# A change to a kernel

A Trainium2 kernel in raw Bass. Each change is traced through the code before it is run; then its result is given, and at the end why.

## The inputs

From the reference program:

~~~python
D_MODEL = 1024
BATCH = 1
SEQ = 256
DEPTH = 2
GRID_W = 64
ROPE_THETA = 10000.0
Q_BLOCK = 128
EPS = 1e-6
PLE_DIM = 256
MLA_HEADS = 8
MLA_Q_LORA = 256
MLA_KV_LORA = 128
MLA_NOPE = 64
MLA_ROPE = 32
MLA_V = 64
GLA_HEADS = 4
GLA_DK = 64
GLA_DV = 128
GLA_GATE_RANK = 16
GLA_GATE_NORM = 16.0
GLA_CHUNK = 64
GQA_HEADS = 16
GQA_KV_HEADS = 4
GQA_HEAD_DIM = 64
N_EXPERTS = 16
EC_CAPACITY_FACTOR = 2
EXPERT_FF = 1024
D_MIX = MLA_HEADS * MLA_V + GLA_HEADS * GLA_DV
EVEN_SPLITS = (MLA_Q_LORA, MLA_KV_LORA, MLA_ROPE,
               GLA_HEADS * GLA_DK, GLA_HEADS * GLA_DK, GLA_HEADS * GLA_DV,
               2 * GLA_GATE_RANK, GLA_HEADS * GLA_DV)
ODD_SPLITS = (GQA_HEADS * GQA_HEAD_DIM, GQA_KV_HEADS * GQA_HEAD_DIM, GQA_KV_HEADS * GQA_HEAD_DIM)
N_EVEN = (DEPTH + 1) // 2
N_ODD = DEPTH // 2
DEEPNORM_ALPHA = (2.0 * DEPTH) ** 0.25
DEEPNORM_BETA = (8.0 * DEPTH) ** -0.25
HEAD_DIM = 64
RET_HEADS = (3 * D_MODEL // 8) // HEAD_DIM
RET_CHUNK = 256
MOBA_TOPK = 3
def setup_inputs(seed=0):
    out = dict(first_inputs(seed))
    for name, value in second_inputs(seed + 1).items():
        if name != "x":
            out[name + "_2"] = value
    return out
def setup_inputs(seed=0):
    import zlib
    import numpy as np
    out = dict(_drawn_inputs(seed))
    spreads = {}
    factors = {'mla_q_norm': 8.0,
     'mla_kv_norm': 8.0,
     'gla_gate_w_fwd': 3.378,
     'gla_gate_b_fwd': 6.922,
     'gla_gate_w_bwd': 3.218,
     'gla_gate_b_bwd': 6.989,
     'gla_norm': 8.0,
     'gqa_q_norm': 8.0,
     'gqa_k_norm': 8.0,
     'ple_gate_b': 8.0,
     'ffn1_norm_2': 3.975,
     'conv_b_2': 2.946,
     'conv_ln_g_2': 28.35,
     'conv_ln_b_2': 26.001,
     'ffn2_norm_2': 5.069,
     'final_norm_2': 7.46,
     'mix_norm_2': 3.729}
    for name, (base, spread) in spreads.items():
        noise = np.random.default_rng([zlib.crc32(name.encode()), seed]).standard_normal(out[name].shape)
        drawn = base * np.exp(spread * noise) if base else spread * noise
        out[name] = __import__('jax').numpy.asarray(drawn.astype(out[name].dtype))
    for name, factor in factors.items():
        out[name] = (out[name] * factor).astype(out[name].dtype)
    return out
~~~

## The kernel

This version passes the check below. Parts that the changes do not touch are left out, as marked.

~~~python
import concourse.bass as bass
import concourse.mybir as mybir
import numpy as np
from concourse.alu_op_type import AluOpType as ALU
F32 = mybir.dt.float32
BF16 = mybir.dt.bfloat16
I32 = mybir.dt.int32
F32R = mybir.dt.float32r
ACT = mybir.ActivationFunctionType
AX = mybir.AxisListType.X
P = 128
SEQ = 256
TILES = SEQ // P
D = 1024
DC = D // P
DEPTH = 2
EPS = 1e-6
ALPHA = (2.0 * DEPTH) ** 0.25
BANK = 512
Q_LORA, KV_LORA, ROPE_A = 256, 128, 32
MLA_HEADS, NOPE, V_DIM = 8, 64, 64
MLA_QK = NOPE + ROPE_A
GLA_HEADS, DK, DV, RANK, CHUNK = 4, 64, 128, 16, 64
N_CHUNKS = SEQ // CHUNK
GLA_WIDTH = GLA_HEADS * DK
GATE_NORM = 16.0
# ... lines 27 to 35 left out
GQA_HEADS, KV_HEADS, HD = 16, 4, 64
# ... lines 37 to 41 left out
RET_HEADS, MOBA_HEADS, CONV_W, KERNEL = 6, 6, 256, 31
RW, MW = RET_HEADS * HD, MOBA_HEADS * HD
# ... lines 44 to 81 left out
        self.sem = nc.alloc_semaphore(name)
        self.base = 0
    def at(self, n):
        return self.base + n
    def advance(self, n):
        self.base += n
class Chain:
    def __init__(self, nc, name):
        self.sem = nc.alloc_semaphore(name)
# ... lines 91 to 103 left out
    def add(self, loads, index, n_loads=1):
# ... lines 105 to 108 left out
    def take(self, n):
        self.taken += n
        return self.taken - n
# ... lines 112 to 114 left out
        for dst, src in self.units[u][0](self.slot(u), index):
            sp.dma_start(dst, src).then_inc(self.arrived[u % WEIGHT_SLOTS], 16)
    def issue(self, sp):
        for u in range(self.issued, min(self.taken + WEIGHT_SLOTS, len(self.units))):
            if u >= WEIGHT_SLOTS:
                sp.wait_ge(self.used, u - WEIGHT_SLOTS + 1)
            self.load(sp, u, self.units[u][1])
            self.issued = u + 1
# ... lines 123 to 169 left out
    for layer in range(DEPTH):
# ... lines 171 to 179 left out
    for layer in range(DEPTH):
# ... lines 181 to 184 left out
def build_program(nc, t, out):
# ... lines 186 to 194 left out
    ln_params = sb("ln_params", 2, D)
    ident = sb("ident", P)
    chunk_masks = sb("chunk_masks", 4, P)
    rope_mla = sb("rope_mla", TILES, 2, ROPE_A // 2)
# ... lines 199 to 204 left out
    norm_cols = sb("norm_cols", DC)
    routers = sb("routers", DEPTH, DC, EXPERTS)
    stat = sb("stat", 128)
# ... lines 208 to 213 left out
    x_hi, x_lo = over("x_hi", "x_cols", 0, DC, SEQ), over("x_lo", "mix_cols", 0, DC, SEQ)
# ... lines 215 to 227 left out
    ps = nc.alloc_psum_tensor("psum", [P, 8, BANK], F32)
    signals = {}
    def signal(name):
        if name not in signals:
            signals[name] = Signal(nc, name)
        return signals[name]
    dve_chain, act_chain, pool_chain = (Chain(nc, n) for n in ("dve_chain", "act_chain", "pool_chain"))
    stream = WeightStream(nc, ring)
# ... lines 236 to 240 left out
    class Arena:
        def __init__(self, at=0):
            self.at = at
        def take(self, *dims):
            n = int(np.prod(dims))
            assert self.at + n <= arena_size, (self.at, n)
            flat = arena[:, self.at:self.at + n]
            self.at += n
            if len(dims) == 1:
                return flat
            names = "abcd"[:len(dims)]
            spec = f"p ({' '.join(names)}) -> p {' '.join(names)}"
            return flat.rearrange(spec, **dict(zip(names[1:], dims[1:])))
    def load_params(sp, *pairs):
        for dst, src in pairs:
            sp.dma_start(dst, src, allow_slow_non_contiguous=True).then_inc(params.sem, 16)
# ... lines 257 to 259 left out
    def params_ready(engine):
        engine.wait_ge(params.sem, params_count[0])
    def spread(row):
        return row.partition_broadcast(P) if len(row.shape) == 1 else row.broadcast_to([P, row.shape[-1]])
    with nc.Block() as block:
        @block.sync
# ... lines 266 to 271 stand in the diff
                (rope_mla[:, :, :, :], t["c_rope_mla"].rearrange("(a p) k f -> p a k f", p=P)),
                (rope_gqa[:, :, :, :], t["c_rope_gqa"].rearrange("(a p) k f -> p a k f", p=P)),
# ... lines 274 to 280 stand in the diff
        @block.gpsimd
        def _(pool):
# ... lines 283 to 298 stand in the diff
            if gain is not None:
                params_ready(act)
            for b in range(DC // 2):
                act.wait_ge(turned.sem, turned.at(b + 1))
                if gain is None:
                    last = act.copy(high[:, 2 * b:2 * b + 2, :], ps[:, b, :].rearrange("p (c q) -> p c q", c=2))
                else:
                    for c in (2 * b, 2 * b + 1):
                        last = act.activation(high[:, c, :], ps[:, b, c % 2 * SEQ:c % 2 * SEQ + SEQ], ACT.Copy,
                                              scale=gain[:, c:c + 1])
                last.then_inc(kept.sem, 1)
        def keep_low(dve):
            for b in range(DC // 2):
# ... lines 312 to 314 left out
                if gain is None:
                    dve.tensor_tensor(low[:, both, :], bank, high[:, both, :].bitcast(F32), ALU.subtract)
                else:
                    for c in (2 * b, 2 * b + 1):
                        dve.scalar_tensor_tensor(out=low[:, c, :], in0=ps[:, b, c % 2 * SEQ:c % 2 * SEQ + SEQ],
# ... lines 320 to 324 left out
    def to_columns(src, high, low, ahead, first_params=(), more_params=()):
        turn, keep_high, keep_low = column_steps(src, high, low)
        with nc.Block() as block:
            @block.sync
            def _(sp):
                load_params(sp, *first_params)
                stream.issue(sp)
                load_params(sp, *more_params)
            @block.tensor
            def _(pe):
                turn(pe)
            @block.scalar
            def _(act):
                keep_high(act)
                ahead.first_high(act)
            @block.vector
            def _(dve):
                keep_low(dve)
                ahead.first_low(dve)
        close_columns()
    class PartedProducts:
        def __init__(self, first, n, x_high, x_low, banks, parts=w_parts, freed=None,
                     x_made=None):
# ... lines 348 to 358 left out
        def part_high(self, act, i, half):
# ... lines 360 to 362 left out
            if k >= 2:
                act.wait_ge(self.done.sem, self.done.at(k - 1))
            src = self.raw(i, half)
            act.copy(self.w_hi[:, half, 0:src.shape[-1]], src).then_inc(self.high.sem, 1)
        def part_low(self, dve, i, half):
            src = self.raw(i, half)
            dve.wait_ge(self.high.sem, self.high.at(2 * i + half + 1))
            dve.tensor_tensor(self.w_lo[:, half, 0:src.shape[-1]], src, self.w_hi[:, half, 0:src.shape[-1]].bitcast(F32),
                              ALU.subtract).then_inc(self.low.sem if half == 0 else stream.used, 1)
# ... lines 372 to 375 left out
        def products(self, pe, i, only=None):
            width = self.width(i)
            for half in (range(2) if only is None else (only,)):
                high, low = (w[:, half, 0:DC // 2 * width].rearrange("p (c n) -> p c n", c=DC // 2) for w in
                             (self.w_hi, self.w_lo))
                for w_part, x_parts in ((high, (self.x_high, self.x_low)), (low, (self.x_high,))):
                    if w_part is high:
                        pe.wait_ge(self.high.sem, self.high.at(2 * i + half + 1))
                        if self.x_made is not None and i == 0:
                            pe.wait_ge(self.x_made.sem, self.x_made.at(half + 1))
                    elif half == 0:
                        pe.wait_ge(self.low.sem, self.low.at(i + 1))
# ... lines 388 to 400 left out
                last.then_inc(self.done.sem, 1)
        def wait(self, engine, i):
            engine.wait_ge(self.done.sem, self.done.at(2 * i + 2))
# ... lines 404 to 406 left out
        return PartedProducts(stream.taken, n, x_hi, x_lo, banks, freed=signal("projection_kept"))
    def project(job, dst, leading=0, extra=None, activated=None):
# ... lines 409 to 414 left out
            def _(sp):
                stream.issue(sp)
            @block.tensor
            def _(pe):
                for k in range(2 * units):
                    job.products(pe, k // 2, k % 2)
                    extra.get("tensor", nothing)(pe, k)
# ... lines 422 to 443 left out
            def _(dve):
                for k in range(2 * units):
                    if k > 1:
                        job.part_low(dve, k // 2, k % 2)
                    extra.get("vector", nothing)(dve, k)
            if "gpsimd" in extra:
                @block.gpsimd
                def _(pool):
                    extra["gpsimd"](pool)
        job.close()
        freed.advance(units * TILES)
    def inverse_root(pool, dst, sums, count):
        n = dst.shape[-1]
        pool_chain.link(pool, pool.tensor_scalar(dst, sums, 1.0 / count, EPS, ALU.mult, ALU.add))
        return pool.tensor_tensor(dst, dst, half_power[:, 0:n], ALU.pow)
    def rotate(engine, first, second, cos, sin, scratch, chain=dve_chain):
# ... lines 460 to 463 left out
        chain.link(engine, engine.tensor_tensor(sc, second, cos, ALU.mult))
        engine.tensor_tensor(first, fc, ss, ALU.subtract)
# ... lines 466 to 472 stand in the diff
        dve.wait_ge(wanted.sem, wanted.at(1))
        dve.wait_ge(got.sem, got.at(1))
        dve_chain.link(dve, dve.tensor_scalar(y[:, 0, :], y[:, 0, :], stats[:, 0, 12:13], stats[:, 0, 14:15],
                                              ALU.subtract, ALU.mult))
        for a in range(TILES):
# ... lines 478 to 484 stand in the diff
        pool_chain.link(pool, pool.tensor_scalar(root, stats[:, :, 13:14], 1.0, EPS, ALU.mult, ALU.add))
        pool_chain.link(pool, pool.tensor_tensor(root, root, half_power[:, 0:TILES].rearrange(
            "p (a u) -> p a u", u=1), ALU.pow))
        pool_chain.link(pool, pool.tensor_tensor(stats[:, :, 15:16], root, stats[:, :, 12:13], ALU.mult))
        pool.tensor_scalar(stats[:, :, 15:16], stats[:, :, 15:16], -1.0, None, ALU.mult).then_inc(got.sem, 1)
    def layer_norm_centre(act, y, stats, got, centred):
        act.wait_ge(got.sem, got.at(1))
        act.activation(y[:, 1, :], y[:, 1, :], ACT.Identity, scale=stats[:, 1, 14:15],
                       bias=stats[:, 1, 15:16]).then_inc(centred.sem, 1)
    def mix_products(job):
# ... lines 495 to 497 left out
        def dve_side(dve):
            for k in range(4):
                if k < 2:
                    chunks = slice(4 * k, 4 * k + 4)
                    dve_chain.link(dve, dve.tensor_copy(x_hi[:, chunks, :], mix_cols[:, chunks, :]))
                    dve.tensor_tensor(mix_lo[:, chunks, :], mix_cols[:, chunks, :], x_hi[:, chunks, :].bitcast(F32),
                                      ALU.subtract).then_inc(job.x_made.sem, 1)
                job.part_low(dve, k // 2, k % 2)
        return act_side, dve_side
    def mix_out_norm():
        wanted, got, centred = (signal(s) for s in ("root_wanted", "root_ready", "tile_centred"))
        job = PartedProducts(stream.take(2), D, x_hi, mix_lo, range(4), x_made=signal("mix_parts_made"))
        act_side, dve_side = mix_products(job)
        y = Arena().take(TILES, D)
        stats = stat[:, 0:32].rearrange("p (a k) -> p a k", a=TILES)
        with nc.Block() as block:
            @block.sync
            def _(sp):
                stream.issue(sp)
            @block.tensor
            def _(pe):
                job.products(pe, 0), job.products(pe, 1)
            @block.scalar
            def _(act):
                act_side(act)
                layer_norm_centre(act, y, stats, got, centred)
            @block.vector
            def _(dve):
                dve_side(dve)
                params_ready(dve)
                for h in range(2):
                    job.wait(dve, h)
                    cols = slice(h * BANK, (h + 1) * BANK)
# ... lines 531 to 539 left out
            def _(pool):
                layer_norm_root(pool, stats, wanted, got)
        job.close()
        job.x_made.advance(2), wanted.advance(1), got.advance(1), centred.advance(1)
    def attention(heads, q_of, k_of, v_of, mix_head, scale, masked, mem, beside=None):
# ... lines 545 to 548 left out
        scores, norm, turned, kept, summed, stored = (signal(s) for s in (
# ... lines 550 to 556 left out
        with nc.Block() as block:
            @block.sync
            def _(sp):
                stream.issue(sp)
            @block.tensor
            def _(pe):
# ... lines 563 to 569 left out
                def turn(h):
# ... lines 571 to 578 left out
                def sum_values(h):
                    pe.wait_ge(kept.sem, kept.at(h + 1))
                    if h >= 4:
                        pe.wait_ge(stored.sem, stored.at(h // 2 - 1))
# ... lines 583 to 669 left out
                def _(pool):
                    beside.gpsimd(pool)
# ... lines 672 to 675 left out
    def even_mixer():
# ... lines 677 to 681 left out
        job = projection(EVEN_IN)
        to_columns(x, x_hi, x_lo, job, more_params=load)
# ... lines 684 to 700 left out
        sums = stat[:, 0:4]
        roots = stat[:, 4:8]
        unit = stream.take(1)
        squared, rooted, scaled, turned, taken, ready, kept, k_made, qk_made, freed = (signal(s) for s in (
# ... lines 705 to 709 left out
        with nc.Block() as block:
            @block.sync
            def _(sp):
                sp.wait_ge(cleared.sem, cleared.at(1))
                load_params(sp, (gate_w[0:RANK, 0:GLA_WIDTH], t["gla_gate_w_fwd"][0]),
                            (gate_w[RANK:2 * RANK, GLA_WIDTH:], t["gla_gate_w_bwd"][0]),
                            (gate_w[2 * RANK:2 * RANK + 1, 0:GLA_WIDTH], t["gla_gate_b_fwd"]),
                            (gate_w[2 * RANK:2 * RANK + 1, GLA_WIDTH:], t["gla_gate_b_bwd"]),
                            (gla_gain, spread(t["gla_norm"][0])))
                stream.issue(sp)
            @block.scalar
            def _(act):
                for a in range(TILES):
                    act.activation(latent[:, a, 0:Q_LORA], h[:, a, O_CQ:O_CQ + Q_LORA], ACT.Square,
                                   accum_out=sums[:, a:a + 1])
                    last = act.activation(latent[:, a, Q_LORA:], h[:, a, O_CKV:O_CKV + KV_LORA], ACT.Square,
                                          accum_out=sums[:, 2 + a:3 + a])
                last.then_inc(squared.sem, 1)
                act.wait_ge(rooted.sem, rooted.at(1))
                act.wait_ge(squared.sem, squared.at(1))
                for a in range(TILES):
                    act.activation(latent[:, a, 0:Q_LORA], h[:, a, O_CQ:O_CQ + Q_LORA], ACT.Copy,
                                   scale=roots[:, a:a + 1])
                    last = act.activation(latent[:, a, Q_LORA:], h[:, a, O_CKV:O_CKV + KV_LORA], ACT.Copy,
                                          scale=roots[:, 2 + a:3 + a])
                last.then_inc(scaled.sem, 1)
                params_ready(act)
                for c in range(3):
                    act.wait_ge(turned.sem, turned.at(c + 1))
                    last = act.activation(latent_cols[:, c, :], ps[:, c, 0:SEQ], ACT.Copy,
                                          scale=norm_cols[:, c:c + 1])
# ... lines 741 to 744 left out
                for a in range(TILES):
                    if a == 0:
                        act.wait_ge(ready.sem, ready.at(1))
# ... lines 748 to 757 left out
                for g in range(MLA_HEADS):
                    act.wait_ge(turned.sem, turned.at(3 + g + 1))
                    dst = (q_cols if g < 4 else k_cols)[0:MLA_QK, 2 * (g % 4):2 * (g % 4) + 2, :]
                    act.copy(dst, ps[0:MLA_QK, g, :].rearrange("p (h q) -> p h q", h=2))
            @block.gpsimd
            def _(pool):
                pool.memset(gate_w, 0.0).then_inc(cleared.sem, 1)
                pool.wait_ge(cleared.sem, cleared.at(1))
                pool_chain.link(pool, pool.memset(lr_cols[2 * RANK:2 * RANK + 1, :], 1.0))
                pool.wait_ge(squared.sem, squared.at(1))
                inverse_root(pool, roots[:, 0:2], sums[:, 0:2], Q_LORA)
                inverse_root(pool, roots[:, 2:4], sums[:, 2:4], KV_LORA).then_inc(rooted.sem, 1)
            @block.tensor
            def _(pe):
# ... lines 772 to 775 left out
                pe.wait_ge(scaled.sem, scaled.at(1))
# ... lines 777 to 793 left out
                for a in range(TILES):
# ... lines 795 to 803 left out
                    last.then_inc(ready.sem if a == 0 else stream.used, 1)
                pe.wait_ge(qk_made.sem, qk_made.at(1))
                for g in range(MLA_HEADS):
                    src = q if g < 4 else k
                    for i in range(4):
                        hd, a = 2 * (g % 4) + i // 2, i % 2
                        last = pe.transpose(ps[0:MLA_QK, g, i * P:(i + 1) * P], src[:, a, hd, :], ident[:, :])
                    last.then_inc(turned.sem, 1)
            @block.vector
            def _(dve):
                half = ROPE_A // 2
                kpe = h[:, :, O_KPE:O_KPE + ROPE_A]
                small = [scratch[:, i, 0:TILES * half].rearrange("p (a f) -> p a f", a=TILES) for i in range(4)]
                dve.wait_ge(lr_turned.sem, lr_turned.at(1))
                dve.tensor_copy(lr_cols[0:2 * RANK, :], ps[0:2 * RANK, 7, 0:SEQ]).then_inc(lr_kept.sem, 1)
                dve_chain.link(dve, rotate(dve, kpe[:, :, 0:half], kpe[:, :, half:], rope_mla[:, :, 0, :],
                                           rope_mla[:, :, 1, :], small))
                for a in range(TILES):
                    dve.tensor_copy(k[:, a, :, NOPE:], kpe[:, a, :].rearrange("p (u r) -> p u r", u=1)
                                    .broadcast_to([P, MLA_HEADS, ROPE_A]))
# ... lines 824 to 826 left out
                dve.scalar_tensor_tensor(out=soft, in0=log_a, scalar=-2.0, in1=logits, op0=ALU.mult,
                                         op1=ALU.add).then_inc(logits_taken.sem, 1)
# ... lines 829 to 848 left out
    def gla(h, base, log_a, gain):
# ... lines 850 to 861 left out
        sums, roots = stat[:, 0:8], stat[:, 8:16]
        turned, taken, cums, exps, scaled, tails = (signal(s) for s in (
            "columns_turned", "columns_taken", "decays_summed", "decay_factors", "columns_decayed",
            "decayed_keys"))
        silus, gains, ups, states, atts, masked, outs, squares, rooted, normed, mixed = (signal(s) for s in (
            "gates_activated", "gates_scaled", "updates_ready", "states_ready", "chunk_scores", "chunk_scores_masked",
            "chunk_outputs", "squares_summed", "root_ready", "outputs_normed", "outputs_turned"))
        updates = [(d, pr, hh, n) for par in (1, 0) for d in range(2) for pr in range(pairs) for hh in range(2)
                   for n in range(par, N_CHUNKS, 2) if n != (N_CHUNKS - 1 if d == 0 else 0)]
        with nc.Block() as block:
            @block.sync
            def _(sp):
                stream.issue(sp)
            @block.tensor
            def _(pe):
# ... lines 877 to 894 left out
                for d in range(2):
                    pe.wait_ge(scaled.sem, scaled.at(d + 1))
# ... lines 897 to 917 left out
                for a in range(TILES):
                    for hd in range(GLA_HEADS):
                        pr, hh = hd // 2, hd % 2
                        bank = 4 + 2 * a + hh
                        cols = slice(pr * DV, (pr + 1) * DV)
# ... lines 923 to 934 left out
                pe.wait_ge(normed.sem, normed.at(1))
# ... lines 936 to 968 left out
            def _(pool):
                pool.wait_ge(squares.sem, squares.at(1))
                inverse_root(pool, roots, sums, DV).then_inc(rooted.sem, 1)
# ... lines 972 to 1031 left out
        job = projection(ODD_IN)
        to_columns(x, x_hi, x_lo, job, more_params=[(gains[:, 0, :], spread(t["gqa_q_norm"][0])),
                                               (gains[:, 1, :], spread(t["gqa_k_norm"][0])),
                                               (ln_params[:, 0, :], spread(t["ln1_g"][1])),
                                               (ln_params[:, 1, :], spread(t["ln1_b"][1]))])
# ... lines 1037 to 1041 left out
        squares = mem.take(TILES * most * HD)
# ... lines 1043 to 1045 left out
        squared, summed, rooted, doubled, turned = (signal(s) for s in (
            "squares_made", "squares_summed", "root_ready", "k_heads_doubled", "columns_turned"))
# ... lines 1048 to 1095 left out
        project(job, h, extra={"scalar": heads_on_scalar, "vector": heads_on_vector, "gpsimd": heads_on_gpsimd})
        with nc.Block() as block:
            @block.sync
            def _(sp):
                stream.issue(sp)
            @block.scalar
            def _(act):
                square_heads(act, 2)
                for b in range((GQA_HEADS // 2 + KV_HEADS) // 2):
                    act.wait_ge(turned.sem, turned.at(b + 1))
                    dst = q_cols[:, 2 * b:2 * b + 2, :] if b < GQA_HEADS // 4 else \
                        k_cols[:, 2 * b - GQA_HEADS // 2:2 * b - GQA_HEADS // 2 + 2, :]
                    act.copy(dst, ps[:, b, :].rearrange("p (c q) -> p c q", c=2))
            @block.vector
            def _(dve):
                sum_heads(dve, 2)
                rotate_heads(dve, 2)
                for a in range(TILES):
                    last = dve.tensor_copy(k_twice[:, a], heads_of(2, h)[:, a].rearrange("p h (u d) -> p h u d", u=1)
                                           .broadcast_to([P, KV_HEADS, 2, HD]))
                last.then_inc(doubled.sem, 1)
            @block.gpsimd
            def _(pool):
                root_heads(pool, 2)
            @block.tensor
            def _(pe):
                for b in range((GQA_HEADS // 2 + KV_HEADS) // 2):
                    if b == GQA_HEADS // 4:
                        pe.wait_ge(doubled.sem, doubled.at(1))
                    for i in range(2):
                        c = 2 * b + i
                        for a in range(TILES):
                            src = h[:, a, c * P:(c + 1) * P] if c < GQA_HEADS // 2 else \
                                k_twice[:, a, c - GQA_HEADS // 2].rearrange("p u d -> p (u d)")
                            last = pe.transpose(ps[:, b, i * SEQ + a * P:i * SEQ + (a + 1) * P], src, ident[:, :])
                    last.then_inc(turned.sem, 1)
# ... lines 1132 to 1174 left out
    def experts(layer):
# ... lines 1176 to 1179 left out
        rest = mem.take(TILES, D)
# ... lines 1181 to 1205 left out
        job = PartedProducts(stream.taken, D, gate_hi, gate_lo, range(4, 8), gate_w_parts)
# ... lines 1207 to 1235 left out
        with nc.Block() as block:
            @block.sync
            def _(sp):
                stream.issue(sp)
# ... lines 1240 to 1325 left out
            def _(dve):
# ... lines 1327 to 1374 left out
                for h in range(2):
                    for a in range(TILES):
                        cols = slice(h * BANK, (h + 1) * BANK)
                        dve.tensor_tensor(rest[:, a, cols], bias[:, cols], ps[:, 4 + 2 * h + a, :],
                                          ALU.add).then_inc(biased.sem, 1)
# ... lines 1380 to 1389 left out
            def _(pool):
                pool.memset(ones, 1.0).then_inc(ones_made.sem, 1)
# ... lines 1392 to 1405 left out
        with nc.Block() as block:
            @block.sync
            def _(sp):
                if tables:
                    tables.load(sp)
                with sp.Fori(0, EXPERTS - 1) as e:
                    for k in range(6):
                        sp.wait_ge(used, e * 6 + (first + k + 1))
                        stream.load(sp, first + k, e + 1)
                stream.issued = first + 6 * EXPERTS
                stream.issue(sp)
# ... lines 1417 to 1455 left out
            def _(act):
                if tables:
                    tables.sines(act)
                with act.Fori(0, EXPERTS) as e:
                    act.wait_ge(used, e * 6 + (first + 2))
                    act.activation(silu_g, ps[:, 4, 0:QW], ACT.Silu).then_inc(silued.sem, 1)
                    act.wait_ge(h_turned.sem, e + h_turned.at(1))
                    act.copy(hc, ps[:, 4, 0:2 * P].rearrange("p (i q) -> p i q", i=2)).then_inc(h_kept.sem, 1)
                    act.wait_ge(used, e * 6 + (first + 5))
                    act.copy(partial[:, 0:BANK], ps[:, 6, :]).then_inc(part_0.sem, 1)
            @block.vector
            def _(dve):
                for a in range(TILES):
                    dve.scalar_tensor_tensor(out=rest[:, a, :], in0=x[:, a, :], scalar=ALPHA, in1=rest[:, a, :],
                                             op0=ALU.mult, op1=ALU.add)
                if tables:
                    tables.reduce_angles(dve)
                with dve.Fori(0, EXPERTS) as e:
                    dve.wait_ge(silued.sem, e + silued.at(1))
                    dve.wait_ge(used, e * 6 + (first + 4))
                    dve.tensor_tensor(hidden, silu_g, ps[:, 5, 0:QW], ALU.mult).then_inc(hid.sem, 1)
                    dve.wait_ge(used, e * 6 + (first + 6))
                    dve.tensor_copy(partial[:, BANK:], ps[:, 7, :]).then_inc(part_1.sem, 1)
            @block.gpsimd
            def _(pool):
                with pool.Fori(0, EXPERTS) as e:
                    pool.wait_ge(used, e * 6 + (first - 2))
                    pool.tensor_copy(tokens_now.rearrange("p c (u s) -> p c u s", u=1),
                                     picked_cols[:, :, bass.ds(e, 1), :]).then_inc(token_set.sem, 1)
                    pool.wait_ge(used, e * 6 + (first + 1))
                    pool.tensor_copy(back_now.rearrange("p (u q) -> p u q", u=1),
                                     spread_back[:, bass.ds(e, 1), :]).then_inc(back_set.sem, 1)
        for s in (token_set, back_set, silued, hid, h_turned, h_kept, part_0, part_1):
            s.advance(EXPERTS)
# ... lines 1490 to 1495 stand in the diff
            def _(sp):
                stream.issue(sp)
            @block.vector
            def _(dve):
                params_ready(dve)
                for h in range(2):
                    for a in range(TILES):
                        cols = slice(h * BANK, (h + 1) * BANK)
                        last = dve.tensor_tensor(rest[:, a, cols], rest[:, a, cols], ps[:, 2 * h + a, :], ALU.add)
                dve_chain.link(dve, last)
                for h in range(2):
# ... lines 1507 to 1526 stand in the diff
                load_params(sp, (norm_cols[:, :], gain_row.rearrange("(c p) -> p c", p=P)), *more_params)
                stream.issue(sp)
            @block.tensor
            def _(pe):
# ... lines 1531 to 1555 stand in the diff
        silu_g = mem.take(2, SEQ)
        hidden = mem.take(2, SEQ)
# ... lines 1558 to 1563 stand in the diff
        body = WEIGHT_SLOTS
        trips = (steps_total - 4) // body
        assert trips * body == steps_total - 4
# ... lines 1567 to 1571 left out
        def down_weights(k):
            return stream.slot(first + k // 2 * 2 + 1)[:, k % 2 * D:(k % 2 + 1) * D]
# ... lines 1574 to 1597 left out
        with nc.Block() as block:
            @block.sync
            def _(sp):
                def reload(u, r):
                    sp.wait_ge(used, r * WEIGHT_SLOTS + (u - WEIGHT_SLOTS + 1))
                    for dst, src in stream.units[u][0](stream.slot(u), r * (WEIGHT_SLOTS // 2 * FG) + stream.units[u][1]):
                        sp.dma_start(dst, src).then_inc(stream.arrived[u % WEIGHT_SLOTS], 16)
                loads = (2 * F_GROUPS - WEIGHT_SLOTS) // WEIGHT_SLOTS
                with sp.Fori(0, loads) as r:
                    for k in range(WEIGHT_SLOTS):
                        reload(first + WEIGHT_SLOTS + k, r)
                stream.issued = first + WEIGHT_SLOTS * (loads + 1)
                stream.issue(sp)
            @block.tensor
            def _(pe):
# ... lines 1613 to 1615 left out
                def down(k, r):
# ... lines 1617 to 1622 left out
                    for a in range(TILES):
                        rows = slice(a * P, (a + 1) * P)
# ... lines 1625 to 1652 left out
            def _(act):
# ... lines 1654 to 1665 left out
                def step(k, r):
# ... lines 1667 to 1670 left out
                    if k < steps_total:
                        act.wait_ge(up_done.sem, shifted(r, body, up_done.at(k + 1)))
                        if k >= 2:
# ... lines 1674 to 1679 stand in the diff
                    dve.wait_ge(hi_up.sem, shifted(r, body, hi_up.at(k + 1)))
                    dve.tensor_tensor(up_lo[:, k % 2], up_weights(k), up_hi[:, k % 2].bitcast(F32), ALU.subtract
                                      ).then_inc(lo_up.sem if k % 2 == 0 else used, 1)
# ... lines 1683 to 1698 left out
                def step(k, r):
                    if k >= 1:
                        low_down(k - 1, r)
                    if k + 1 < steps_total:
                        low_up(k + 1, r)
                    if k < steps_total:
# ... lines 1705 to 1717 stand in the diff
        z = mem.take(TILES, IN_2)
        conv_mem = Arena(mem.at)
        decay = mem.take(RET_HEADS, TILES, SEQ)
# ... lines 1721 to 1727 left out
        after = mem.at
        scratch = mem.take(4, 2 * RET_HEADS * ROT_RET)
        moba_scratch = mem.take(TILES, 4, 2 * MOBA_HEADS * ROT_MOBA)
        centred, square, root = mem.take(2, SEQ), mem.take(2, SEQ), mem.take(2, SEQ)
# ... lines 1732 to 1783 left out
        job = projection(IN_2, range(6))
# ... lines 1785 to 1789 left out
        project(job, z, leading=2 * CONV_W, extra={"tensor": conv_on_tensor, "scalar": conv_on_scalar, "vector": conv_on_vector,
                   "gpsimd": conv_on_gpsimd},
            activated={o_ca: (CONV_W, ACT.Sigmoid), o_rg // BANK * BANK: (o_rg % BANK, ACT.Silu)})
# ... lines 1793 to 1797 left out
        means, centre_ready, sq, variances, rooted, scaled = (signal(s) for s in (
            "means_ready", "centred_ready", "squares_made", "variances_ready", "root_ready", "tokens_scaled"))
        with nc.Block() as block:
            @block.sync
            def _(sp):
                load_params(sp, (decay, t["c_decay"].rearrange("h a p q -> p h a q")))
                stream.issue(sp)
# ... lines 1805 to 1811 left out
            def _(act):
                act.wait_ge(centre_ready.sem, centre_ready.at(1))
                act.activation(square, centred, ACT.Square).then_inc(sq.sem, 1)
                act.wait_ge(variances.sem, variances.at(1))
                act.activation(root, ps[:, 7, :].rearrange("p (c q) -> p c q", c=2), ACT.Sqrt,
                               bias=EPS).then_inc(rooted.sem, 1)
# ... lines 1818 to 1821 left out
                act.wait_ge(scaled.sem, scaled.at(1))
                for c in range(2):
                    act.activation(mix_cols[:, 2 * RW // P + c, :], centred[:, c, :], ACT.Silu,
                                   scale=conv_norm[:, 0, c:c + 1], bias=conv_norm[:, 1, c:c + 1])
            @block.vector
            def _(dve):
# ... lines 1828 to 1838 left out
                dve.tensor_tensor(centred, centred, root, ALU.mult).then_inc(scaled.sem, 1)
            @block.gpsimd
            def _(pool):
                for a in range(TILES):
                    last = rotate_heads(pool, pool_chain, a, o_mq, moba_scratch[:, a], ROT_RET, ROT_MOBA)
                last.then_inc(rotated_moba.sem, 1)
# ... lines 1845 to 1867 left out
        squares = mem.take(TILES, RW)
        beside_mem = mem.at
        s_buf = Arena(beside_mem + 4 * TILES * SEQ).take(2, TILES, SEQ)
        sums, roots = stat[:, 64:64 + TILES * RET_HEADS], stat[:, 80:80 + TILES * RET_HEADS]
        ret_scores, decayed, outs, outs_kept, summed, rooted, normed, mixed = (signal(s) for s in (
# ... lines 1873 to 1875 left out
        class Retention:
            @staticmethod
            def tensor(pe, step):
# ... lines 1879 to 1902 left out
                elif step is None:
                    pe.wait_ge(normed.sem, normed.at(1))
# ... lines 1905 to 1910 left out
            def vector(dve, step):
# ... lines 1912 to 1922 left out
                elif step == 1:
                    dve.wait_ge(outs_kept.sem, outs_kept.at(1))
                    dve.tensor_reduce(sums.rearrange("p (a h) -> p a h", a=TILES),
                                      squares.rearrange("p a (h d) -> p a h d", d=HD), AX,
                                      ALU.add).then_inc(summed.sem, 1)
                elif step == 3:
                    dve.wait_ge(rooted.sem, rooted.at(1))
# ... lines 1930 to 1934 left out
                    dve.tensor_tensor(y, y, z[:, :, o_rg:o_rg + RW], ALU.mult).then_inc(normed.sem, 1)
            @staticmethod
            def scalar(act, step):
                if step == -1:
                    act.wait_ge(outs.sem, outs.at(RET_HEADS))
                    act.copy(y, ps[:, 4:4 + TILES, 0:RW])
                    act.activation(squares, ps[:, 4:4 + TILES, 0:RW], ACT.Square).then_inc(outs_kept.sem, 1)
                elif step is None:
# ... lines 1943 to 1946 left out
            def gpsimd(pool):
                pool.wait_ge(summed.sem, summed.at(1))
                inverse_root(pool, roots, sums, HD).then_inc(rooted.sem, 1)
        half = lambda i: slice(i % 2 * HD, i % 2 * HD + HD)
        attention(MOBA_HEADS, lambda i: qk_cols[half(i), 2 * rc + i // 2, :],
                  lambda i: qk_cols[half(i), 3 * rc + i // 2, :],
                  lambda i, b: z[:, b, o_mv + i * HD:o_mv + (i + 1) * HD], RET_HEADS, HD ** -0.5, True,
                  Arena(beside_mem), beside=Retention)
        ret_scores.advance(RET_HEADS), decayed.advance(RET_HEADS), outs.advance(RET_HEADS)
        for s in (outs_kept, summed, rooted, normed, mixed):
# ... lines 1957 to 1962 stand in the diff
                stream.issue(sp)
            @block.tensor
            def _(pe):
                job.products(pe, 0), job.products(pe, 1)
# ... lines 1967 to 1972 stand in the diff
                for h in range(2):
# ... lines 1974 to 1987 stand in the diff
                load_params(sp, (ln_params[:, 0, :], spread(t["final_norm_2"])))
                for a in range(TILES):
# ... lines 1990 to 2004 stand in the diff
                dve.wait_ge(rooted.sem, rooted.at(1))
                for a in range(TILES):
                    dve.scalar_tensor_tensor(out=normed[:, a, :], in0=x[:, a, :], scalar=roots[:, a:a + 1],
                                             in1=ln_params[:, 0, :], op0=ALU.mult, op1=ALU.mult).then_inc(done.sem, 1)
# ... lines 2009 to 2015 left out
    for layer in range(DEPTH):
        ffn(t["ffn1_norm_2"][layer])
        second_mixer(layer)
        ffn(t["ffn2_norm_2"][layer])
# ... lines 2020 to 2038 left out
~~~

## The check

Each version is built for the chip and then run in the instruction-level simulator with its race detector on. The run must end, and the outputs must be finite and agree with the reference within bounds. A version can fail by a data race, a semaphore race, a deadlock, NaN or inf, wrong values, a read of memory that it has not written, or a refusal by the build. The simulator fills memory that was never written with NaN and refuses most reads of bytes that still belong to an earlier tile. The race detector takes semaphore waits and drains, with what follows from them, as order. Queue order serves between TensorE's matmuls and transposes, except in the row-tile case below; on another engine it does not order a compute instruction's write after an earlier compute instruction's read, whatever the distance. It also counts as data races, when nothing orders them, two engines on one PSUM bank and 32-partition quadrant, reads included; two matmuls from different row tiles of one tiling mode into one bank and quadrant; and two Pool instructions in which different Q7 cores both read or both write the same 16 partitions, the cores being counted from each operand's start partition. A wait on an engine's compute instruction covers its earlier compute instructions. Most reads of SBUF or PSUM bytes last written under another tensor's name are refused, padding included.

## Change 1, to the kernel above

~~~diff
--- before.py
+++ after.py
@@ -266,6 +266,7 @@
         def _(sp):
             sp.dma_start(x[:, :, :], t["x"][0].rearrange("(a p) d -> p a d", p=P)).then_inc(setup_loaded.sem, 16)
             sp.dma_start(ident[:, :], t["c_ident"]).then_inc(setup_loaded.sem, 16)
+            stream.issue(sp)
             load_params(
                 sp,
                 (chunk_masks[:, :, :], t["c_chunk_masks"]),
@@ -274,7 +275,6 @@
                 (causal[:, :], t["c_causal"]),
                 (group_mean[:, :], t["c_group_mean"]),
             )
-            stream.issue(sp)
             for layer in range(DEPTH):
                 sp.dma_start(routers[:, layer], t["router_w"][layer].rearrange("(c p) e -> p c e", p=P)
                              ).then_inc(routers_loaded.sem, 16)
@@ -283,16 +283,20 @@
             pool.memset(ones_row[:, :], 1.0)
             pool.memset(zeros_bf[:, :], 0.0)
             pool.memset(half_power[:, :], -0.5)
-    def column_steps(src, high, low, gain=None, src_ready=()):
+    def column_steps(src, high, low, gain=None, root_diag=None, roots_ready=None):
         turned, kept = signal("columns_turned"), signal("columns_high_kept")
         def turn(pe):
             setup_ready(pe)
-            for ready in src_ready:
-                pe.wait_ge(ready.sem, ready.at(1))
+            if roots_ready is not None:
+                pe.wait_ge(roots_ready.sem, roots_ready.at(1))
             for c in range(DC):
                 for a in range(TILES):
-                    last = pe.transpose(ps[:, c // 2, (c % 2) * SEQ + a * P:(c % 2) * SEQ + (a + 1) * P],
-                                        src[:, a, c * P:(c + 1) * P], ident[:, :])
+                    dst = ps[:, c // 2, (c % 2) * SEQ + a * P:(c % 2) * SEQ + (a + 1) * P]
+                    rows = src[:, a, c * P:(c + 1) * P]
+                    if roots_ready is None:
+                        last = pe.transpose(dst, rows, ident[:, :])
+                    else:
+                        last = pe.matmul(dst, rows, root_diag[:, a, :], start=True, stop=True)
                 if c % 2:
                     last.then_inc(turned.sem, 1)
         def keep_high(act):
@@ -466,7 +470,7 @@
         return engine.tensor_tensor(second, fs, sc, ALU.add)
     def norm_stats(dve, y, stats, h, a):
         return dve.bn_stats(stats[:, a, 6 * h:6 * h + 6], y[:, a, h * BANK:(h + 1) * BANK])
-    def layer_norm_steps(dve, y, stats, wanted, got, centred):
+    def layer_norm_steps(dve, y, stats, wanted, got, centred, updated=None):
         for a in range(TILES):
             last = dve.bn_aggr(stats[:, a, 12:14], stats[:, a, 0:12])
         last.then_inc(wanted.sem, 1)
@@ -478,7 +482,9 @@
             if a == 1:
                 dve.wait_ge(centred.sem, centred.at(1))
             dve_chain.link(dve, dve.tensor_tensor(y[:, a, :], y[:, a, :], ln_params[:, 0, :], ALU.mult))
-            dve.tensor_tensor(x[:, a, :], y[:, a, :], ln_params[:, 1, :], ALU.add)
+            last = dve.tensor_tensor(x[:, a, :], y[:, a, :], ln_params[:, 1, :], ALU.add)
+            if updated is not None:
+                last.then_inc(updated.sem, 1)
     def layer_norm_root(pool, stats, wanted, got):
         pool.wait_ge(wanted.sem, wanted.at(1))
         root = stats[:, :, 14:15]
@@ -1490,6 +1496,7 @@
         if tables:
             tables.reduced.advance(1)
         wanted, got, centred = signal("root_wanted"), signal("root_ready"), signal("tile_centred")
+        updated = signal("tiles_updated") if layer == DEPTH - 1 else None
         stats = stat[:, 0:32].rearrange("p (a k) -> p a k", a=TILES)
         with nc.Block() as block:
             @block.sync
@@ -1507,20 +1514,28 @@
                     for a in range(TILES):
                         last = norm_stats(dve, rest, stats, h, a)
                 dve_chain.link(dve, last)
-                layer_norm_steps(dve, rest, stats, wanted, got, centred)
+                layer_norm_steps(dve, rest, stats, wanted, got, centred, updated)
             @block.scalar
             def _(act):
                 layer_norm_centre(act, rest, stats, got, centred)
+                if updated is not None:
+                    sum_squares(act, updated)
             @block.gpsimd
             def _(pool):
                 layer_norm_root(pool, stats, wanted, got)
         wanted.advance(1), got.advance(1), centred.advance(1)
-    def rms_columns(gain_row, normed_at, ahead, more_params=()):
-        normed = Arena(normed_at).take(TILES, D)
-        sums, roots = stat[:, 0:TILES], stat[:, TILES:2 * TILES]
-        squares, rooted = signal("squares_summed"), signal("root_ready")
-        scaled = [signal(f"tile_{a}_scaled") for a in range(TILES)]
-        turn, keep_high, keep_low = column_steps(normed, x_hi, x_lo, gain=norm_cols, src_ready=scaled)
+        if updated is not None:
+            updated.advance(TILES)
+    square_sums, square_roots = stat[:, 112:112 + TILES], stat[:, 114:114 + TILES]
+    def sum_squares(act, updated):
+        for a in range(TILES):
+            act.wait_ge(updated.sem, updated.at(a + 1))
+            act.activation(Arena(a * D).take(D), x[:, a, :], ACT.Square, accum_out=square_sums[:, a:a + 1])
+    def rms_columns(gain_row, diag_at, ahead, more_params=()):
+        root_diag = Arena(diag_at).take(TILES, P)
+        rooted, spread_out = signal("root_ready"), signal("root_diagonals_ready")
+        turn, keep_high, keep_low = column_steps(x, x_hi, x_lo, gain=norm_cols, root_diag=root_diag,
+                                               roots_ready=spread_out)
         with nc.Block() as block:
             @block.sync
             def _(sp):
@@ -1531,25 +1546,20 @@
                 turn(pe)
             @block.scalar
             def _(act):
-                for a in range(TILES):
-                    last = act.activation(normed[:, a, :], x[:, a, :], ACT.Square, accum_out=sums[:, a:a + 1])
-                last.then_inc(squares.sem, 1)
                 ahead.first_high(act)
-                act.wait_ge(rooted.sem, rooted.at(1))
-                act.activation(normed[:, 0, :], x[:, 0, :], ACT.Copy, scale=roots[:, 0:1]).then_inc(scaled[0].sem, 1)
                 keep_high(act)
             @block.vector
             def _(dve):
+                dve.wait_ge(rooted.sem, rooted.at(1))
+                for a in range(TILES):
+                    last = dve.tensor_scalar(root_diag[:, a, :], ident[:, :], square_roots[:, a:a + 1], None, ALU.mult)
+                last.then_inc(spread_out.sem, 1)
                 ahead.first_low(dve)
-                dve.wait_ge(rooted.sem, rooted.at(1))
-                dve.tensor_scalar(normed[:, 1, :], x[:, 1, :], roots[:, 1:2], None,
-                                  ALU.mult).then_inc(scaled[1].sem, 1)
                 keep_low(dve)
             @block.gpsimd
             def _(pool):
-                pool.wait_ge(squares.sem, squares.at(1))
-                inverse_root(pool, roots, sums, D).then_inc(rooted.sem, 1)
-        squares.advance(1), rooted.advance(1), scaled[0].advance(1), scaled[1].advance(1)
+                inverse_root(pool, square_roots, square_sums, D).then_inc(rooted.sem, 1)
+        rooted.advance(1), spread_out.advance(1)
         close_columns()
     def ffn(gain_row):
         mem = Arena(13312)
@@ -1558,6 +1568,7 @@
         steps_total = 2 * F_GROUPS
         first = stream.taken
         used = stream.used
+        updated = signal("tiles_updated")
         names = ("up_high_kept", "up_low_kept", "down_high_kept", "down_low_kept", "up_products_ready",
                  "down_products_done", "ffn_gates_activated", "hidden_parts_made")
         hi_up, lo_up, hi_down, lo_down, up_done, down_done, silued, made = (signal(n) for n in names)
@@ -1674,6 +1685,7 @@
                             act.wait_ge(made.sem, shifted(r, 3 * body, made.at(3 * k - 5)))
                         act.activation(silu_g[:, k % 2, :], ps[:, 4 + k % 2, 0:SEQ], ACT.Silu).then_inc(silued.sem, 1)
                 all_steps(act, step, steps_total + 1)
+                sum_squares(act, updated)
             @block.vector
             def _(dve):
                 def low_up(k, r):
@@ -1705,13 +1717,15 @@
                         hidden_parts(k, r)
                 all_steps(dve, step, steps_total + 1)
                 dve.wait_ge(down_done.sem, down_done.at(steps_total))
-                for h in range(2):
-                    for a in range(TILES):
+                for a in range(TILES):
+                    for h in range(2):
                         cols = slice(h * BANK, (h + 1) * BANK)
-                        dve.scalar_tensor_tensor(out=x[:, a, cols], in0=ps[:, 2 * h + a, :], scalar=0.5,
-                                                 in1=x[:, a, cols], op0=ALU.mult, op1=ALU.add)
+                        last = dve.scalar_tensor_tensor(out=x[:, a, cols], in0=ps[:, 2 * h + a, :], scalar=0.5,
+                                                        in1=x[:, a, cols], op0=ALU.mult, op1=ALU.add)
+                    last.then_inc(updated.sem, 1)
         for s in (hi_up, hi_down, up_done, down_done, silued):
             s.advance(steps_total)
+        updated.advance(TILES)
         lo_up.advance(F_GROUPS), lo_down.advance(F_GROUPS), made.advance(3 * steps_total)
     def second_mixer(layer):
         mem = Arena()
@@ -1957,6 +1971,7 @@
             s.advance(1)
         job = PartedProducts(stream.take(2), D, x_hi, mix_lo, range(4), x_made=signal("mix_parts_made"))
         act_side, dve_side = mix_products(job)
+        updated = signal("tiles_updated")
         with nc.Block() as block:
             @block.sync
             def _(sp):
@@ -1967,6 +1982,7 @@
             @block.scalar
             def _(act):
                 act_side(act)
+                sum_squares(act, updated)
             @block.vector
             def _(dve):
                 dve_side(dve)
@@ -1974,14 +1990,15 @@
                     job.wait(dve, h)
                     for a in range(TILES):
                         cols = slice(h * BANK, (h + 1) * BANK)
-                        dve.tensor_tensor(x[:, a, cols], x[:, a, cols], ps[:, 2 * h + a, :], ALU.add)
+                        last = dve.tensor_tensor(x[:, a, cols], x[:, a, cols], ps[:, 2 * h + a, :], ALU.add)
+                        if h == 1:
+                            last.then_inc(updated.sem, 1)
         job.close()
-        job.x_made.advance(2)
+        job.x_made.advance(2), updated.advance(TILES)
     def final_norm():
         normed = Arena().take(TILES, D)
-        sums, roots = stat[:, 0:TILES], stat[:, TILES:2 * TILES]
-        squares, rooted, done, stored = (signal(s) for s in ("squares_summed", "root_ready", "tokens_scaled",
-                                                            "output_stored"))
+        roots = square_roots
+        rooted, done, stored = (signal(s) for s in ("root_ready", "tokens_scaled", "output_stored"))
         with nc.Block() as block:
             @block.sync
             def _(sp):
@@ -1990,15 +2007,9 @@
                     sp.wait_ge(done.sem, done.at(a + 1))
                     sp.dma_start(out[0, a * P:(a + 1) * P, :], normed[:, a, :]).then_inc(stored.sem, 16)
                 sp.wait_ge(stored.sem, 16 * TILES)
-            @block.scalar
-            def _(act):
-                for a in range(TILES):
-                    last = act.activation(normed[:, a, :], x[:, a, :], ACT.Square, accum_out=sums[:, a:a + 1])
-                last.then_inc(squares.sem, 1)
             @block.gpsimd
             def _(pool):
-                pool.wait_ge(squares.sem, squares.at(1))
-                inverse_root(pool, roots, sums, D).then_inc(rooted.sem, 1)
+                inverse_root(pool, roots, square_sums, D).then_inc(rooted.sem, 1)
             @block.vector
             def _(dve):
                 params_ready(dve)
~~~

### Trace

1. Hunks in order.
- Setup `sync`: `stream.issue(sp)` moves ahead of `load_params`.
- `column_steps`: `src_ready` goes. `root_diag` and `roots_ready` arrive, and the transpose may become a matmul into banks 0..3.
- `layer_norm_steps`: optional increments of `tiles_updated`.
- `experts`: for layer 1 only, `updated`, a trailing `sum_squares` and `advance(TILES)`.
- New `square_sums` = stat 112:114, `square_roots` = stat 114:116. `sum_squares` writes arena 0..2047.
- `rms_columns`: no `normed`, a 2x128 diagonal buffer, signal `root_diagonals_ready`; `squares_summed` and `tile_*_scaled` go.
- `ffn`: ACT appends `sum_squares`, and the DVE residual loop becomes tile-major with increments.
- Mixer output: increments at h = 1, and `sum_squares` on ACT.
- `final_norm`: its squares block goes, and Pool reads `square_sums`.

2. Setup. At this point `taken` is as the setup left it, presumably 0, so the loop covers units below `WEIGHT_SLOTS`. The `if u >= WEIGHT_SLOTS` wait is then not reached. The loads go to ring slots and the per-slot `arrived` semaphores, while parameters use `params.sem`. Neither sequence waits on the other, so swapping them cannot block. The `x` and `ident` loads keep their places.

3. Is the matmul the right product? The call is `pe.matmul(dst, rows, root_diag[:, a, :], start=True, stop=True)`. Stationary `rows` is x[token, 128 columns], and moving is diag[token, token']. The Trainium skill's tensor-engine page gives `lhsT.T @ rhs`, so out[d, t'] = sum over t of x[t, d]*diag[t, t'] = x[t', d]*root[t']. That is the transpose of the scaled tile, and it is 128x128. For c = 0, a = 0 it lands in bank 0, columns 0..127; c = 3, a = 1 gives bank 1, columns 384..511; c = 7, a = 1 gives bank 3, columns 384..511. Both operands are ordinary 4-byte SBUF data. Off-diagonal terms are finite x times exact 0, so they add nothing.

4. Four such matmuls share a bank, each with `start=True`. The Trainium skill's PSUM page says a first matmul clears the bits of its whole bank, not the data. Each is a complete group, so nothing accumulates afterwards, and earlier columns keep their values. All four use the full array, so there is no row-tile conflict. `turned` increments after odd c, as before, four in all.

5. Diagonal construction: `dve.wait_ge(rooted.sem, rooted.at(1))`, then `tensor_scalar(root_diag[:, a, :], ident[:, :], square_roots[:, a:a + 1], None, ALU.mult)` for a = 0, 1, with the last incrementing `spread_out`. The wait on that covers a = 0 too. PE waits `roots_ready.at(1)`. `ident` and the scalar both start at partition 0, so the quadrants agree. `ident` was loaded by DMA at setup and waited for in `setup_ready(pe)` in earlier blocks; block ends carry that over. Does `root_diag` collide with the weight parts of `ahead`? It takes 256 words at the start of a region where 2048 words of `normed` had to stay apart from the weight parts that `first_high` and `first_low` write. The smaller buffer lies within it.

6. Order inside `rms_columns`. Pool: inverse root, no wait, then `rooted`. DVE: `rooted`, diagonals, `first_low`, `keep_low`. ACT: `first_high`, `keep_high`. PE: `spread_out`, turn. `first_high` needs only weight arrival; `first_low` needs `first_high`; `keep_high` needs `turned`; `keep_low` needs `kept`. There is no cycle. One increment and `advance(1)` each for `rooted` and `spread_out` match.

7. Pool no longer waits on squares. Who wrote `square_sums`, and is it ordered? ACT wrote it in the preceding block. The removed code had ACT read `x` in its first instruction with DVE's writes in the previous block, so the block boundary is what already orders engines. Pool's read rests on that same boundary. Inside `inverse_root`, the tensor_scalar is linked before the pow.

8. Is every use preceded by a fresh sum? ffn1 in layer 0 follows the last first-half `experts(1)`, whose `updated` exists because `layer == DEPTH - 1`. `second_mixer` follows ffn1. ffn2 follows the mixer output. Layer 1's ffn1 follows ffn2, and `final_norm` follows the last ffn2. The call order of the first half is left out, but x is overwritten by the layer norm in `experts`. Printed stat users reach 0:32, 64:76 and 80:92, so 112:116 is free of them, and 116 is below 128.

9. Signal counts. ffn: for a = 0, h = 0 then h = 1, `last` increments: base+1, then base+2 for a = 1. ACT waits `at(1)`, reads x[:, 0], then `at(2)`, reads x[:, 1]. Mixer: h = 0 has no increments; h = 1 gives a = 0 then a = 1. A wait covers the earlier h = 0 instructions. `experts`: one per a. Each site advances by 2. Only DVE increments, so no wait can be met by another source. With layer 0 `updated` is None, and `mix_out_norm` passes none; both are guarded.

10. The scratch write at `Arena(a * D).take(D)` is the suspicious one. In `experts`, could it hit `rest` while DVE reads it? The position of `rest` is left out, but its start r is at least 0, so tile 1 starts at r + 1024. The a = 0 scratch 0..1023 can touch only tile 0 of `rest`, whose last read is the add that increments `updated` to 1. The a = 1 scratch waits for 2, after the last read of tile 1. ACT's own centring write of tile 1 precedes `centred`, which DVE waited for before count 2, so that write is ordered too.

11. In `ffn`, `mem = Arena(13312)` suggests that weight parts lie below. DVE waits `down_done.at(steps_total)` before any residual op. The last down product follows the up parts, hidden parts and PE reads. ACT therefore writes 0..1023 only after those consumers. `silu_g` and `hidden` are at 13312 and up. DVE on tile 1 touches PSUM and x[:, 1], while ACT reads x[:, 0], which is disjoint. ACT uses no PSUM here, so there is no bank conflict with DVE.

12. In the mixer output block, both `job.wait(dve, h)` calls precede the first increment, so all products have ended before scratch is written. Parts and `mix_lo` are no longer read. Could data meant to survive sit in arena 0..2047? After `ffn`, `second_mixer` puts `z` at 0 with TILES * IN_2 words, so nothing kept for its later stages can sit there; after the mixer, nothing in the arena is carried.

13. `final_norm`: `normed` at arena 0 is written by DVE over scratch from a previous block. `done` counts are unchanged. The lines after its block are left out, so a leftover use of `squares` cannot be seen. Unprinted call sites of `rms_columns` pass the second argument as before; only a keyword call would break.

14. Weighing. The buffers, counts and algebra all close. The riskiest new access is ACT's square scratch over arena 0..2047 in `experts` and `ffn`; `act.wait_ge(updated.sem, updated.at(a + 1))` closes it, with DVE's `down_done` wait behind it in `ffn`. The remaining doubt is in unprinted lines. The forecast is that the version passes.

Verdict before the run: it passes the check (chance of passing: 88 in 100).

### Result

The version failed with a data race.

~~~text
RaceCondition: Single-core race (core 0)
READ(rope_mla) without proper synchronization with prior op WRITE(rope_mla) that updates params_loaded to 32, but this READ only waited on params_loaded >= 0. The prior op is SDMA packets on HWDGE queue of SP (qSPDynamicHW) engines 0,1,2,3,4,5,6,7,8,9,10,11,12,13,14,15 (#10 on engine 0).
Prior Instruction I-82 :  SP DMACopy out=[dt.float32@rope_mla_set:[[64, 128], [32, 2], [1, 32]]] in=[dt.float32@in_c_rope_mla_set:[[32, 128], [4096, 2], [1, 32]]] queue=qSPDynamicHW mode=Copy oob_is_err=True cce_op=AluOpType.bypass single_packet=False ant_dge_precooked=True  update:S[params_loaded]+=16
Current Instruction I-593 : DVE TensorTensor out=[dt.float32@arena_set+15232:[[18296, 128], [1, 32]]] in=[dt.float32@arena_set+384:[[18296, 128], [1984, 2], [1, 16]], dt.float32@rope_mla_set:[[64, 128], [32, 2], [1, 16]]] op=AluOpType.mult 
~~~

## Trying a fix

The message pairs the setup DMA that writes `rope_mla`, the second pair of `load_params`, hence `params_loaded` to 32, with the DVE product `first * cos` in `rotate`, which reads `rope_mla[:, :, 0, :]` in `even_mixer`. DVE's known wait on that semaphore is 0. Its only printed wait before this read in that block is `lr_turned`; `params_ready(act)` covers ACT alone. Before the change, the first weights were issued behind the parameters, so an awaited weight increment, landing after each engine's earlier writes, likely implied the table too. The moved `stream.issue(sp)` puts those increments in front, and step 2 asked only about blocking. A repair must give DVE its own wait on the parameters. Placing it before `rotate` keeps the early weight issue; restoring the order would undo that. Block ends then carry the order to later readers of the other setup tables.

~~~diff
--- before.py
+++ after.py
@@ -823,4 +823,5 @@
                 dve.wait_ge(lr_turned.sem, lr_turned.at(1))
                 dve.tensor_copy(lr_cols[0:2 * RANK, :], ps[0:2 * RANK, 7, 0:SEQ]).then_inc(lr_kept.sem, 1)
+                params_ready(dve)
                 dve_chain.link(dve, rotate(dve, kpe[:, :, 0:half], kpe[:, :, half:], rope_mla[:, :, 0, :],
                                            rope_mla[:, :, 1, :], small))
~~~

DVE now waits for every parameter load issued so far, including 32 for `rope_mla`. The block's own `gate_w` loads need only Pool's `cleared`, which precedes any Pool wait, so no cycle forms; `lr_kept` is still signalled first. ACT already waits in the same way, and no count changes. The remaining risk is an unprinted early reader of another setup table, or a second fault in the squares and diagonal code that this race hid. Chance of passing: 85 in 100.

The patched version passed the check.

The run confirms that DVE's own wait ends the reported race and that no second fault stops this check; the patched version was not run on a chip. It cures the fault and keeps the early weight issue. The count also takes in this block's `gate_w` and `gla_gain` loads, which the rotation does not read, so the rotation can no longer overlap them. A wait of DVE's own is one repair, not the only one as "must" in the try has it: a wait on the parameters by another engine, ahead of a signal that DVE waits for before the rotation, would order the read as well. That no other reader of the setup tables lacks its order rests on the run, because many of the kernel's lines are left out.

## Why change 1 failed

The deciding rule is that a reader of what a DMA on SP's queue writes must be ordered, by its own wait or through another engine's, after the DMA's full completion count, or after that of a later DMA of the same queue over the same engines. It comes from the race message and from the Trainium skill's DMA page, by which a semaphore increment lands only after every earlier write from that SDMA engine. Before the change the tables went out first, so a weight's full arrival, passed on through ACT, likely covered them; which wait carried it is not printed. A chip has the same missing order and may read the table's bytes before they have landed; this was not run on a chip.

The trace in hindsight. Step 2 went wrong. It asked only whether the swap could block: "Neither sequence waits on the other, so swapping them cannot block". That says nothing about the consumers of the parameter tables, some of which may have relied on parameters being issued before weights. Step 14 went wrong with it: it named the square scratch as the riskiest access, left the moved issue out of its weighing and forecast a pass.

The gap could be seen in the printed code: ACT has `params_ready(act)` in the block that reads the table, and no printed DVE line there has its counterpart. Step 5 leaned on `setup_ready` for `ident`, which has its own semaphore `setup_loaded`; the same question about the tables on `params.sem` was not put. The trace spent its care on scratch, counts and the diagonal product, and the patched version passed with those lines unchanged.

To carry over. When a change reorders DMA issues on a queue, list every reader of the data now issued later and find the wait that covers it, its own or one passed on by another engine. A reader covered only by the arrival of a DMA that now goes out first loses its order.
